# A change to a kernel

A Trainium2 kernel in raw Bass. Each change is traced through the code before it is run; then its result is given, and at the end why.

## The inputs

From the reference program:

~~~python
D_MODEL = 1024
BATCH = 1
SEQ = 128
DEPTH = 2
DEC_BATCH = 1
DEC_SEQ = 512
PAST_LEN = 128
GRID_W = 64
EPS = 1e-6
F_MIN = 1e-20
CHUNK = 64
H_A = 8
DK_A = 128
DV_A = D_MODEL // H_A
F_A = H_A * DK_A
DVT_A = H_A * DV_A
HGRN_IN = F_A + DVT_A + F_A + F_A + DVT_A
H_B = 4
DK_B = D_MODEL // 2 // H_B
DV_B = D_MODEL // H_B
KT_B = H_B * DK_B
DVT_B = H_B * DV_B
QKV_B = 2 * KT_B + DVT_B
GLA_RANK = 16
GATE_NORM = 16.0
CONV_K = 3
GLA_IN = QKV_B + DVT_B + 2 * GLA_RANK
P_HEADS = 8
N_KEYS = 128
N_EXPERTS = N_KEYS * N_KEYS
P_TOPK = 16
P_QDIM = 256
P_HALF = P_QDIM // 2
PEER_CHUNK = 128
N_A = (DEPTH + 1) // 2
N_B = DEPTH // 2
kernel_name = "hybrid_hgrn2_gla_peer_diffusion_step"
f32 = jnp.float32
_drawn_inputs = setup_inputs
def setup_inputs(seed: int = 0) -> dict:
    key = jax.random.key(seed)
    ks = jax.random.split(key, 26)
    nrm = lambda k, shape, s: jax.random.normal(k, shape, jnp.float32) * s
    return {
        "x_prompt": nrm(ks[0], (BATCH, SEQ, D_MODEL), 1.0),
        "x_sample": nrm(ks[1], (DEC_BATCH, DEC_SEQ, D_MODEL), 1.0),
        "state_hgrn": nrm(ks[2], (DEC_BATCH, N_A, 2, H_A, DK_A, DV_A), 0.5),
        "state_gla": nrm(ks[3], (DEC_BATCH, N_B, 2, H_B, DK_B, DV_B), 1.0),
        "c": nrm(ks[4], (DEC_BATCH, D_MODEL), 1.0),
        "c_ctx": nrm(ks[5], (D_MODEL,), 1.0),
        "ada_w": nrm(ks[6], (DEPTH, D_MODEL, 6 * D_MODEL), 0.5 * D_MODEL ** -0.5),
        "ada_b": nrm(ks[7], (DEPTH, 6 * D_MODEL), 0.02),
        "norm1_w": 1.0 + nrm(ks[8], (DEPTH, D_MODEL), 0.02),
        "norm2_w": 1.0 + nrm(ks[9], (DEPTH, D_MODEL), 0.02),
        "final_norm_w": 1.0 + nrm(ks[10], (D_MODEL,), 0.02),
        "hgrn_w_in": nrm(ks[11], (N_A, D_MODEL, HGRN_IN), D_MODEL ** -0.5),
        "hgrn_lb": nrm(ks[12], (N_A, 2, F_A), 0.5),
        "hgrn_gnorm_w": 1.0 + nrm(ks[13], (N_A, DV_A), 0.02),
        "hgrn_w_out": nrm(ks[14], (N_A, DVT_A, D_MODEL), DVT_A ** -0.5),
        "gla_w_in": nrm(ks[15], (N_B, D_MODEL, GLA_IN), D_MODEL ** -0.5),
        "gla_conv_w": nrm(ks[16], (N_B, CONV_K, CONV_K, QKV_B), 1.0 / CONV_K),
        "gla_w_gate": nrm(ks[17], (N_B, 2, GLA_RANK, KT_B), GLA_RANK ** -0.5),
        "gla_b_gate": nrm(ks[18], (N_B, 2, KT_B), 0.1),
        "gla_gnorm_w": 1.0 + nrm(ks[19], (N_B, DV_B), 0.02),
        "gla_w_out": nrm(ks[20], (N_B, DVT_B, D_MODEL), DVT_B ** -0.5),
        "peer_w_q": nrm(ks[21], (DEPTH, D_MODEL, P_HEADS * P_QDIM), D_MODEL ** -0.5),
        "peer_keys": nrm(ks[22], (DEPTH, P_HEADS, 2, N_KEYS, P_HALF), P_HALF ** -0.5),
        "peer_u": nrm(ks[23], (DEPTH, N_EXPERTS, D_MODEL), D_MODEL ** -0.5),
        "peer_v": nrm(ks[24], (DEPTH, N_EXPERTS, D_MODEL), 0.5),
    }
def setup_inputs(seed=0):
    import zlib
    import numpy as np
    out = dict(_drawn_inputs(seed))
    spreads = {}
    factors = {'state_hgrn': 8.0,
     'state_gla': 5.08,
     'norm2_w': 3.202,
     'final_norm_w': 2.923,
     'hgrn_gnorm_w': 5.205,
     'gla_gnorm_w': 8.0}
    for name, (base, spread) in spreads.items():
        noise = np.random.default_rng([zlib.crc32(name.encode()), seed]).standard_normal(out[name].shape)
        drawn = base * np.exp(spread * noise) if base else spread * noise
        out[name] = __import__('jax').numpy.asarray(drawn.astype(out[name].dtype))
    for name, factor in factors.items():
        out[name] = (out[name] * factor).astype(out[name].dtype)
    return out
~~~

## The kernel

This version passes the check below. Parts that the changes do not touch are left out, as marked.

~~~python
import numpy as np
from contextlib import ExitStack
import concourse.bass as bass
from concourse import mybir
F32 = mybir.dt.float32
F32R = mybir.dt.float32r
BF16 = mybir.dt.bfloat16
U32 = mybir.dt.uint32
U16 = mybir.dt.uint16
I32 = mybir.dt.int32
ALU = mybir.AluOpType
ACT = mybir.ActivationFunctionType
AX = mybir.AxisListType
P = 128
D = 1024
DC = D // P
TS, TC = 512, 128
T = TS + TC
NT = T // P
# ... lines 20 to 22 left out
EPS = 1e-6
# ... lines 24 to 35 left out
RING = 8
VEC = {}
# ... lines 38 to 47 left out
def alone(eng, passed):
    eng.sem_inc(passed, 1)
def halves():
    return [(0, slice(0, HALF)), (1, slice(HALF, T))]
def parts():
    return [(0, slice(0, TS)), (1, slice(TS, T))]
class Mixer:
    def __init__(self, kind):
        self.gla = kind == "gla"
        self.heads = 4 if self.gla else 8
        self.dv = D // self.heads
# ... lines 59 to 127 left out
def setup(nc, a, c, x_sp, x_saved):
# ... lines 129 to 132 left out
    with ExitStack() as s:
# ... lines 134 to 151 left out
        sq = [sb(f"sq{i}", [P, T]) for i in range(2)]
# ... lines 153 to 157 left out
        ada_mm, row_out, row_turned, mod_done, iot, sig, rows_z, squared, gathered = (sem(n) for n in
# ... lines 159 to 180 left out
        def _(pool):
# ... lines 182 to 199 left out
            for k in range(1, DC):
                pool.wait_ge(squared, k + 1)
# ... lines 202 to 222 left out
        def _(dve):
# ... lines 224 to 263 left out
            NCB = NB // P
            def add_bias(n):
                l, at = n // NBL, n % NBL * NCB
                bias = c["vec"][:, VEC["ada_b"] + 48 * l + at:VEC["ada_b"] + 48 * l + at + NCB]
                dve.wait_ge(row_turned, n + 1)
                nc.vector.tensor_tensor(c["mod"][:, l, at:at + NCB, :], pc[n % 2][:, :, :],
                                        bias.unsqueeze(2).to_broadcast([P, NCB, 2]), ALU.add).then_inc(mod_done, 1)
# ... lines 271 to 283 left out
        def _(act):
# ... lines 285 to 297 left out
            def square(k):
                if k >= 3:
                    act.wait_ge(gathered, k - 2)
                act.activation(sq[k % 2][:, :] if k else c["acc"][:, :], xT[:, k, :], ACT.Square).then_inc(squared, 1)
# ... lines 302 to 319 left out
                    last = nc.tensor.transpose(pt[g % 2][:, 0, :], rows[:, g, :], c["ident"][:, :])
# ... lines 321 to 352 left out
class Norm:
# ... lines 354 to 356 left out
        self.spread = [spread_s[:, t, :] for t in range(NT - 1)] + [spread_c]
        self.by = [spread_s.rearrange("p t n -> p (t n)"), spread_c]
        self.w0 = VEC["norm2" if which else "norm1"] + 8 * layer
        self.sh, self.sc = 24 * which, 24 * which + 8
        self.inv = c["inv"][:, 0:NT]
        self.summed, self.inverted, self.rooted, self.spread_done, self.y_done, self.hi_done, self.lo_done = (
            sem(n) for n in ("n_summed", "n_inverted", "n_rooted", "n_spread_done", "n_y_done", "n_hi_done",
                             "n_lo_done"))
    def tensor(self, pe):
# ... lines 366 to 369 left out
        last.then_inc(self.summed, 1)
        pe.wait_ge(self.rooted, 1)
        for t in range(NT):
            last = nc.tensor.matmul(self.spread[t], self.inv[:, t:t + 1].to_broadcast([P, P]), c["ident"][:, :],
                                    start=True, stop=True)
        last.then_inc(self.spread_done, 1)
    def root(self, act):
        act.wait_ge(self.inverted, 1)
        act.activation(self.inv, self.inv, ACT.Sqrt).then_inc(self.rooted, 1)
    def high(self, act, k):
        act.wait_ge(self.y_done, k + 1)
        for v, cols in parts():
            last = act.activation(self.h_hi[:, k, cols], self.y[k % 3][:, cols], ACT.Identity,
                                  bias=self.c["mod"][:, self.layer, self.sh + k, v:v + 1])
        last.then_inc(self.hi_done, 1)
    def vector(self, dve):
        nc, c = self.nc, self.c
        dve.wait_ge(self.summed, 1)
# ... lines 388 to 390 left out
        dve.drain().then_inc(self.inverted, 1)
# ... lines 392 to 418 left out
        for i, cols in halves():
# ... lines 420 to 430 left out
def mixer(nc, a, c, mx, h_hi, h_lo, weights, out, layer, x_saved):
    oT = c["x"]
    NV, DV, NCH, TURNS, H = mx.nv, mx.dv, mx.nch, mx.turns, mx.heads
    w_in = a["gla_w_in" if mx.gla else "hgrn_w_in"][0].rearrange("(k p) n -> p k n", p=P)
    s0 = a["state_gla" if mx.gla else "state_hgrn"][0, 0]
    s_new = out[3 if mx.gla else 2][0, 0]
    w_out = a["gla_w_out" if mx.gla else "hgrn_w_out"][0].rearrange("(k p) n -> p k n", p=P)
    gw = VEC["gla_g" if mx.gla else "hgrn_g"]
    w_raw, w_hi, w_lo = weights
    L, E = len(mx.late), len(mx.early)
    KEY_TURNS = [(g, [(g + n, d, t) for n, (d, t) in enumerate(tiles)]) for g, tiles in (
        (0, [(0, 0), (0, 1), (0, 2), (0, 3)]), (4, [(0, 4), (1, 0), (1, 1), (1, 2)]), (8, [(1, 3), (1, 4)]))]
    VALUES = NT * NV
    VALUE_TURNS = [list(range(n, min(n + 4, VALUES))) for n in range(0, VALUES, 4)]
    NG = len(KEY_TURNS) + len(VALUE_TURNS)
    KVR = 4 // NV
    WITH_STATE = [(0, 0), (0, 1), (0, 2), (0, 4), (1, 3), (1, 2), (1, 1), (1, 4)]
    tag = "gla" if mx.gla else "hgrn"
    UNIT_G = 1.0 / 16.0 if mx.gla else 1.0
    STEPS = [1, 2, 4, 8, 16, 32, 64]
    FINE_AT = [5 * P + n * NF * FINE for n in range(2)] + [8 * P + n * NF * FINE for n in range(3)]
    with ExitStack() as s:
        sb = lambda n, sh, dt=F32: s.enter_context(nc.sbuf_tensor(f"{n}_{tag}", sh, dt))
        sem = stage_semaphores(nc, s, f"_{tag}")
        ps = lambda n, sh: s.enter_context(nc.psum_tensor(f"{n}_{tag}", sh, F32))
        zc = sb("zc", [P, 2, T])
        k2 = sb("k2", [P, 2, T]) if mx.gla else None
# ... lines 458 to 461 left out
        v = sb("v", [P, NV, T])
        og = sb("og", [P, NV, T])
# ... lines 464 to 467 left out
        S = sb("S", [P, 2, NT, DV])
        pp = [ps(f"pp{i}", [P, 512]) for i in range(2)]
        pS = ps("pS", [P, 12 * P])
        pT = ps("pT", [P, 4, P])
        pX = ps("pX", [P, 4, P])
        pO = ps("pO", [P, 4, P])
# ... lines 474 to 484 stand in the diff
        kept = [sem(f"kept{d}") for d in range(2)]
        w_loaded = [sem(f"w_loaded{i}") for i in range(2)]
        if mx.gla:
            wg = sb("wg", [P, 2, P])
            lowT = sb("lowT", [P, T])
            wg_in, wg_zero, conv_done, v_ready, sig_done, kd_done, ln_done, logs_done = (sem(n) for n in (
                "wg_in", "wg_zero", "conv_done", "v_ready", "sig_done", "kd_done", "ln_done", "logs_done"))
        block = s.enter_context(nc.Block())
# ... lines 493 to 499 stand in the diff
        per_buf = [len([j for j in range(NCH) if j % 2 == b]) for b in range(2)]
        early_buf = [len([j for j in range(L, NCH) if j % 2 == b]) for b in range(2)]
        ODD = NCH % 2
# ... lines 503 to 505 left out
        def column(h, j):
            _, col0, step = mx.chunks[j]
            return h * step + (col0 + (step if j >= L else 0))
# ... lines 509 to 514 left out
        def w_out_made(b):
            return (H - 1) * NCH + (PRE + E + L + b + 1)
        def w_out_loaded(b):
            return loaded_value(H - 1, L - 2 + b) + 16
        def turn_of(j):
            return j
        def halves_done(h, turn, i):
            return h * (2 * TURNS) + (2 * (PRE + TURNS - L + turn) + i + 1)
        def before(h, j):
            if j >= 2 and not (isinstance(h, int) and h == -1 and j - 2 < L):
                return 0, j - 2
            if isinstance(h, int) and h == -1:
# ... lines 527 to 564 left out
        def out_slot(t):
            if t < 3:
                return (pO, pX, pT)[t][:, 0:NV, :]
            first = (0, 8 * P)[t - 3]
            return pS[:, first:first + NV * P].rearrange("p (v t) -> p v t", t=P)
        def tap_ap(h, y, x, tap0):
            n = 3 * y + x
            first = (VEC["conv"] + 16 * n if n < 8 else VEC["conv8"]) + tap0[0]
            return c["vec"][:, bass.ds(h * tap0[1] + first, 1)]
        @block.sync
        def _(sp):
# ... lines 576 to 585 left out
            def head(h, final):
                sp.wait_ge(o_done, h * NT + 1)
                alone(sp, sp_passed)
                sp.wait_ge(s_out, h * 32 + 32)
                sp.dma_start(S[:, 0, 0, :], s0[0][bass.ds(h, 1)].rearrange("o p v -> p (o v)")).then_inc(s_in, 16)
                sp.dma_start(S[:, 1, 3, :], s0[1][bass.ds(h, 1)].rearrange("o p v -> p (o v)")).then_inc(s_in, 16)
# ... lines 592 to 598 left out
                if final:
                    for b in range(2):
                        sp.wait_ge(*lo_done(h, L - 2 + b))
# ... lines 602 to 606 left out
                for d in range(2):
                    sp.dma_start(s_new[d][bass.ds(h, 1)].rearrange("o p v -> p (o v)"), S[:, d, 4, :]) \
                        .then_inc(s_out, 16)
            sp.sem_inc(s_out, 32)
# ... lines 611 to 621 left out
            sp.wait_ge(s_out, 32 * H + 32)
        @block.gpsimd
        def _(pool):
            def lo(h, j):
                pool.wait_ge(w_hi_done, chunks_done(h, j))
                b = j % 2
                pool.tensor_tensor(w_lo[b][:, :, :], w_raw[b][:, :, :], w_hi[b][:, :, :].bitcast(F32),
                                   ALU.subtract).then_inc(lo_done(h, j)[0], 1)
            def head(h, final):
                for n in range(NV):
                    pool.wait_ge(gate_in, h * NV + (n + 1))
                    pool.tensor_tensor(og[:, n, :], og[:, n, :], sig_og, ALU.mult).then_inc(gate_done, 1)
# ... lines 634 to 658 left out
        def _(act):
# ... lines 660 to 672 left out
            def copy(dst, turn, h, func=ACT.Copy, bias=None, which=BOTH):
                for i in which:
                    cols = halves()[i][1]
# ... lines 676 to 679 left out
                    act.activation(dst[:, cols], pp[i][:, 0:HALF], func, **kw).then_inc(copied, 1)
            def value_chunk(h, n, which=BOTH):
                for i in which:
                    cols = halves()[i][1]
# ... lines 684 to 686 left out
                    act.activation(zc[:, n, cols], pp[i][:, 0:HALF], ACT.Copy).then_inc(copied, 1)
# ... lines 688 to 701 left out
            def decays(h):
# ... lines 703 to 713 left out
                act.activation(zc[:, 1, :], zc[:, 0, :], ACT.Sigmoid).then_inc(q_sig_done, 1)
                act.drain()
                alone(act, act_passed)
                for d in range(2):
                    oml, lb = (c[n][:, bass.ds(h + 8 * d, 1)] for n in ("oml", "lb"))
                    act.activation(f2[:, d, :], g2[:, d, :], ACT.Identity, scale=oml, bias=lb)
                act.drain().then_inc(f_ready, 1)
                for d in range(2):
                    act.activation(run[:, 1 + 2 * d, :], run[:, 1 + 2 * d, :], ACT.Identity,
                                   scale=c["oml"][:, bass.ds(h + 8 * d, 1)])
                act.drain().then_inc(qk_ready, 1)
            def decay_exp(h):
                act.wait_ge(logs_done, h + 1)
                act.activation(f2[:, :, :], g2[:, :, :], ACT.Exp, scale=UNIT_G).then_inc(f_ready, 1)
# ... lines 728 to 732 left out
            def turned_copies(h, g0, groups):
                for i, (first, n) in enumerate(groups):
                    g = g0 + i
                    act.wait_ge(turned, h * NG + (g + 1))
                    act.activation(tt[:, first:first + n, :], turned_bank(g)[:, 0:n, :], ACT.Copy).then_inc(turned_out, 1)
            def turned_keys(h):
                turned_copies(h, 0, [(first, len(tiles)) for first, tiles in KEY_TURNS])
            def turned_values(h):
                turned_copies(h, len(KEY_TURNS), [(10 + tiles[0], len(tiles)) for tiles in VALUE_TURNS])
            def output_gates(h, n, final, which=BOTH):
                if 0 in which:
                    if n:
                        act.wait_ge(gate_done, h * NV + n)
                    elif not (isinstance(h, int) and h == 0):
                        act.wait_ge(gated, h)
                for i in which:
                    cols = halves()[i][1]
                    act.wait_ge(proj, halves_done(h, NV + n, i))
                    act.activation(sig_og[:, cols], pp[i][:, 0:HALF], ACT.Sigmoid)
                    last = act.activation(og[:, n, cols], pp[i][:, 0:HALF], ACT.Copy)
                    last.then_inc(copied, 1)
                if 1 in which:
                    act.drain().then_inc(gate_in, 1)
                    next_hi(h, NV + n, final)
            def squares(h):
                act.drain()
                for n in range(NV):
# ... lines 760 to 768 stand in the diff
                if mx.gla:
                    convolved = [k2[:, 0, :], k2[:, 1, :], v[:, 0, :], v[:, 1, :]]
                    def sig(j):
# ... lines 772 to 779 left out
                    act.activation(kd, run[:, 1, :], ACT.Copy, scale=2.0).then_inc(kd_done, 1)
# ... lines 781 to 783 left out
                    value_chunk(h, 1, (0,))
                    keep(h, 2, 4)
                    value_chunk(h, 1, (1,))
                    next_hi(h, 1, final)
# ... lines 788 to 798 stand in the diff
                    if not final:
                        early(h, 0)
                    turned_values(h)
                    if not final:
# ... lines 803 to 806 left out
                else:
# ... lines 808 to 815 left out
                        early(h, 0, (0,))
                    if not first_of(h):
                        roots(h - 1)
                    keep(h, 5, 7)
# ... lines 820 to 827 stand in the diff
                        early(h, 2)
                        decays(h + 1)
                for t in range(NT):
                    act.wait_ge(o_done, h * NT + (1 + t + 1))
                    act.activation(oT[:, bass.ds(h * NV, NV), t * P:(t + 1) * P], out_slot(t), ACT.Copy) \
                        .then_inc(o_out, 1)
                    if t == 2 and mx.gla and not final:
                        decay_exp(h + 1)
                squares(h)
                if final:
                    for b in range(2):
                        act.wait_ge(w_loaded[b], w_out_loaded(b))
                        act.wait_ge(proj, halves_done(h, L - 2 + b, 1))
                        act.activation(w_hi[b][:, :, :], w_raw[b][:, :, :], ACT.Copy).then_inc(w_hi_done, 1)
                    roots(h)
            act.sem_inc(o_out, 1)
            nm.root(act)
            if mx.gla:
                act.wait_ge(w_loaded[0], 16)
                act.activation(w_hi[0][:, :, :], w_raw[0][:, :, :], ACT.Copy).then_inc(w_hi_done, 1)
            else:
                hi(-1, L)
            for k in range(DC):
                nm.high(act, k)
                if k == 2 and not mx.gla:
                    hi(-1, L + 1)
            act.wait_ge(x_saved, 16 * layer + 16)
            if mx.gla:
                for i, cols in halves():
                    act.wait_ge(proj, i + 1)
                    act.activation(lowT[:, cols], pp[i][:, 0:HALF], ACT.Copy).then_inc(copied, 1)
                hi(-1, L)
                hi(-1, L + 1)
# ... lines 861 to 863 left out
            if mx.gla:
# ... lines 865 to 870 left out
        def _(dve):
# ... lines 872 to 876 left out
            def conv(h, j0, half):
# ... lines 878 to 883 left out
                for y, x in taps[4 * half:4 * half + 4]:
                    r0, r1 = max(0, 1 - y), min(ROWS, ROWS + 1 - y)
                    w0, w1 = max(0, 1 - x), min(GRID_W, GRID_W + 1 - x)
                    for j in pair:
# ... lines 888 to 890 left out
                        if y == 1:
                            u0, u1 = TS + max(0, 1 - x), TS + min(TC, TC + 1 - x)
                            nc.vector.scalar_tensor_tensor(dst[:, u0:u1], zsl[:, u0 + x - 1:u1 + x - 1],
                                                           tap_ap(h, y, x, where[j]), dst[:, u0:u1], ALU.mult, ALU.add)
                        nc.vector.scalar_tensor_tensor(
                            gd[:, r0:r1, w0:w1], gz[:, r0 + y - 1:r1 + y - 1, w0 + x - 1:w1 + x - 1],
                            tap_ap(h, y, x, where[j]), gd[:, r0:r1, w0:w1], ALU.mult, ALU.add)
# ... lines 898 to 905 left out
            def lo(h, j, final):
                if j < L or not final:
                    b = j % 2
                    dve.wait_ge(w_hi_done, chunks_done(h, j))
                    nc.vector.tensor_sub(w_lo[b][:, :, :], w_raw[b][:, :, :], w_hi[b][:, :, :].bitcast(F32)) \
                        .then_inc(lo_dve, 1)
            def head(h, final):
                def silu(j):
                    dve.wait_ge(sig_done, h * 4 + (j + 1))
                    return nc.vector.scalar_tensor_tensor(dests[j], convolved[j], scales[j], g2[:, j % 2, :],
                                                          ALU.mult, ALU.mult)
# ... lines 917 to 919 left out
                def gate(h):
                    dve.wait_ge(squared, h * NV + NV)
                    dve.wait_ge(gate_done, h * NV + NV)
                    alone(dve, dve_passed)
                    for n in range(NV):
                        o = oT[:, bass.ds(h * NV + n, 1), :].rearrange("p o t -> p (o t)")
                        last = nc.vector.scalar_tensor_tensor(o, o, c["vec"][:, gw + n:gw + n + 1], og[:, n, :],
# ... lines 927 to 939 stand in the diff
                        pairs = tots[s][:, :, :].rearrange("p d (n h) -> p d n h", h=2)
                        nc.vector.tensor_mul(tots[s + 1][:, :, :], pairs[:, :, :, 0], pairs[:, :, :, 1])
                        for d in range(2):
                            dve.wait_ge(kept[d], h * len(STEPS) + (s + 1))
# ... lines 944 to 946 left out
                dve.wait_ge(o_done, h * NT + 1)
                if mx.gla:
# ... lines 949 to 952 left out
                    decayed_queries()
                    double(0, 2)
                    lo(h, 2, final)
                    if not first:
# ... lines 957 to 969 stand in the diff
                    dve.drain().then_inc(v_ready, 1)
                else:
                    dve.wait_ge(q_sig_done, h + 1)
                    nc.vector.tensor_mul(q, zc[:, 0, :], zc[:, 1, :])
# ... lines 974 to 979 left out
                    double(0, 1)
                    lo(h, 2, final)
                    if not first:
# ... lines 983 to 992 stand in the diff
                    fine = pS[:, FINE_AT[t0]:FINE_AT[t1 - 1] + NF * FINE].rearrange("p (t l j) -> p t l j", l=NF, j=FINE)
                    nc.vector.tensor_mul(fm[:, t0:t1], fine, c["fine_mask"][:, :, :].unsqueeze(1)
                                         .to_broadcast([P, t1 - t0, NF, FINE]))
                dve.drain()
                nc.vector.tensor_reduce(near[:, :, :], fm.rearrange("p t l j -> p t j l"), AX.X, ALU.add)
                dve.drain()
                nc.vector.tensor_copy(am[:, :, :].rearrange("p t (b j) -> p t b j", j=FINE),
                                      near[:, :, :].unsqueeze(2).to_broadcast([P, NT, P // FINE, FINE]))
                dve.drain()
                nc.vector.copy_predicated(am[:, :, :].rearrange("p t j -> p (t j)"),
                                          c["coarse_mask"][:, :, :].rearrange("p t j -> p (t j)").bitcast(U16),
                                          pS[:, 0:NT * P]).then_inc(masked, 1)
                dve.wait_ge(s_in, h * 32 + 32)
                for i, (d, t) in enumerate(WITH_STATE):
                    dve.wait_ge(kv, h * 8 + (i // KVR + 1) * KVR)
                    r = (i % KVR) * NV
                    update = (pX, pO)[i // KVR % 2][:, r:r + NV, :].rearrange("p a b -> p (a b)")
                    if t == NT - 1:
                        nc.vector.tensor_copy(S[:, d, t, :], update)
                    else:
                        nxt = t + 1 if d == 0 else t - 1
                        nc.vector.scalar_tensor_tensor(S[:, d, nxt, :], S[:, d, t, :], ebl[:, d, t:t + 1],
                                                       update, ALU.mult, ALU.add)
# ... lines 1016 to 1021 stand in the diff
                    dve.wait_ge(w_hi_done, chunks_done(h + 1, 0))
                    nc.vector.tensor_sub(w_lo[0][:, :, :], w_raw[0][:, :, :], w_hi[0][:, :, :].bitcast(F32)) \
                        .then_inc(lo_first, 1)
                if mx.gla and not final:
                    dve.wait_ge(copied, halves_done(h, L + 1, 1))
# ... lines 1027 to 1030 left out
            if mx.gla:
                dve.wait_ge(copied, halves_done(-1, L + 1, 1))
# ... lines 1033 to 1040 left out
        def _(pe):
            pe.sem_inc(o_done, 1)
            def free(h, turn, i):
                if not (isinstance(h, int) and h == -1 and PRE == 0 and turn == L):
                    pe.wait_ge(copied, halves_done(h, turn - 1, i))
            def project(h, j):
                pe.wait_ge(*lo_done(h, j))
                for i, cols in halves():
                    free(h, j, i)
                    split_product(nc, pp[i][:, 0:HALF], w_hi[j % 2], w_lo[j % 2], h_hi, h_lo, cols).then_inc(proj, 1)
            def project_early(h, j0):
                for j in range(j0, NCH):
                    project(h, j)
                if mx.gla:
                    pe.wait_ge(wg_in, h * 32 + 64)
                    for d in range(2):
                        for i, cols in halves():
                            free(h, NCH + d, i)
                            nc.tensor.matmul(pp[i][:, 0:HALF], wg[96:128, d, :], lowT[96:128, cols],
# ... lines 1060 to 1081 stand in the diff
                    for r, src in enumerate(tiles):
                        last = nc.tensor.transpose(turned_bank(g)[:, r, :], src, c["ident"][:, :])
                    last.then_inc(turned, 1)
                def turn_values():
                    if mx.gla:
                        pe.wait_ge(v_ready, h + 1)
                    for i, tiles in enumerate(VALUE_TURNS):
                        turn(len(KEY_TURNS) + i, [v[:, n % NV, n // NV * P:(n // NV + 1) * P] for n in tiles])
                def level_scores(t, l):
                    if l < 3:
                        blocks = ([(64 * b, 64 - 64 * b, 64) for b in range(2)], [(64 * b, 64 * b, 64) for b in range(2)],
                                  [(32 * b, 32 * b, 32) for b in range(4)])[l]
                        for r, col, n in blocks:
                            nc.tensor.matmul(pS[r:r + n, t * P + col:t * P + col + n], ex[:, 1, l, t * P + r:t * P + r + n],
# ... lines 1096 to 1098 left out
                def near_scores(t, slot, keys, queries):
                    at = FINE_AT[t] + slot * FINE
                    for r in range(0, P, FINE):
                        tok = slice(t * P + r, t * P + r + FINE)
                        last = nc.tensor.matmul(pS[r:r + FINE, at:at + FINE], keys[:, tok], queries[:, tok],
                                                start=True, stop=True)
                    return last
                pe.wait_ge(o_out, h * NT + 1)
                for d in range(2):
                    pe.wait_ge(run_at[d], h * (len(STEPS) + 1) + (len(STEPS) + 1))
                for g, (first, tiles) in enumerate(KEY_TURNS):
                    turn(g, [run[:, 1 + 2 * d, t * P:(t + 1) * P] for _, d, t in tiles])
                if not mx.gla:
# ... lines 1112 to 1124 stand in the diff
                for t in range(NT):
                    last = near_scores(t, NF - 1, kd, q)
                last.then_inc(att, 1)
                if mx.gla:
                    turn_values()
                pe.wait_ge(turned_out, h * NG + NG)
                for i, (d, t) in enumerate(WITH_STATE):
                    if i >= 2 * KVR and i % KVR == 0:
                        pe.wait_ge(s_done, h * 8 + (i - KVR))
                    r = (i % KVR) * NV
                    nc.tensor.matmul((pX, pO)[i // KVR % 2][:, r:r + NV, :], tt[:, d * NT + t, :],
                                     tt[:, 10 + t * NV:10 + t * NV + NV, :], start=True, stop=True).then_inc(kv, 1)
                if not final:
                    project_early(h, L + 1 if mx.gla else L + 2)
                pe.wait_ge(masked, h + 2)
                pe.wait_ge(s_done, h * 8 + 8)
                for t in range(NT):
                    tok = slice(t * P, (t + 1) * P)
                    for vv in range(NV):
                        terms = [(tt[:, 10 + t * NV + vv, :], am[:, t, :])]
                        if t < NT - 1:
                            terms += [(S[:, d, t, vv * P:(vv + 1) * P], run[:, 2 * d, tok]) for d in range(2)]
                        for n, (lhsT, rhs) in enumerate(terms):
                            last = nc.tensor.matmul(out_slot(t)[:, vv, :], lhsT, rhs, start=(n == 0),
                                                    stop=(n == len(terms) - 1))
                    last.then_inc(o_done, 1)
# ... lines 1151 to 1156 stand in the diff
            if mx.gla:
                project(-1, L)
            project_early(-1, L + 1)
            head(0, False)
# ... lines 1161 to 1163 left out
def mix_out(nc, a, c, mx, h_hi, h_lo, weights, x_sp, layer):
    AHEAD = 2
    w_out = a["gla_w_out" if mx.gla else "hgrn_w_out"][0].rearrange("(k p) n -> p k n", p=P)
    w_raw, w_hi, w_lo = weights
    oT = c["x"]
    with ExitStack() as s:
        sb = lambda n, sh, dt=F32: s.enter_context(nc.sbuf_tensor(f"{n}_mo{layer}", sh, dt))
        sem = stage_semaphores(nc, s, f"_mo{layer}")
        ps = lambda n, sh: s.enter_context(nc.psum_tensor(f"{n}_mo{layer}", sh, F32))
        x = sb("x", [P, DC, T])
        sq = sb("sq", [P, DC, T])
        pp = [[ps(f"pp{j}_{i}", [P, 512]) for i in range(2)] for j in range(AHEAD)]
        hi_done, lo_done, w_hi_done, w_lo_done, proj, added, x_ready, squared, x_in = (sem(n) for n in (
            "hi_done", "lo_done", "w_hi_done", "w_lo_done", "proj", "added", "x_ready", "squared", "x_in"))
# ... lines 1178 to 1195 left out
        def _(act):
# ... lines 1197 to 1200 left out
            def square(k):
                act.wait_ge(x_ready, k + 1)
                act.activation(sq[:, k, :] if k else c["acc"][:, :], c["x"][:, k, :], ACT.Square).then_inc(squared, 1)
# ... lines 1204 to 1234 left out
        def _(dve):
# ... lines 1236 to 1239 left out
            def gather(k):
                dve.wait_ge(squared, k + 1)
# ... lines 1242 to 1258 left out
def retrieve(nc, a, c, h_hi, h_lo, chosen, layer):
# ... lines 1260 to 1263 left out
    with ExitStack() as s:
        sb = lambda n, sh, dt=F32: s.enter_context(nc.sbuf_tensor(f"{n}_re{layer}", sh, dt))
        sem = stage_semaphores(nc, s, f"_re{layer}")
        ps = lambda n, sh: s.enter_context(nc.psum_tensor(f"{n}_re{layer}", sh, F32))
# ... lines 1268 to 1282 left out
        pS = [ps(f"pS{i}", [P, 8, P]) for i in range(2)]
# ... lines 1284 to 1288 left out
        dve_passed = sem("dve_passed")
# ... lines 1290 to 1304 left out
        nm = Norm(nc, c, h_hi, h_lo, layer, 1, sem, y, pS[0][:, 0, 0:NT], pS[1][:, 0:4, :], pS[1][:, 4, :])
# ... lines 1306 to 1343 left out
        def _(act):
# ... lines 1345 to 1350 left out
            def copies(h, b):
# ... lines 1352 to 1354 left out
                for i, cols in halves():
                    act.wait_ge(proj, h * 4 + (4 + 2 * b + i + 1))
                    act.activation(qT[b][:, cols], pq[i][:, 0:HALF], ACT.Copy).then_inc(q_out, 1)
# ... lines 1358 to 1396 left out
        def _(pe):
# ... lines 1398 to 1400 left out
            def project(h, b, turns=True):
                pe.wait_ge(k_loaded[b], h * 16 + 16)
                pe.wait_ge(k_out, h * 2 + (1 + b))
                nc.tensor.transpose(pk[:, :], kraw[b][:, :], c["ident"][:, :]).then_inc(k_turned, 1)
                pe.wait_ge(w_lo_done, h * 2 + (2 + b + 1))
                for i, cols in halves():
                    if i == 1 and turns:
                        turn_row(h - 1, b)
                    pe.wait_ge(q_out, h * 4 + (1 + 2 * b + i))
                    split_product(nc, pq[i][:, 0:HALF], w_hi[b], w_lo[b], h_hi, h_lo, cols).then_inc(proj, 1)
# ... lines 1411 to 1420 left out
            nc.tensor.transpose(pk[:, :], kraw[0][:, :], c["ident"][:, :]).then_inc(k_turned, 1)
# ... lines 1422 to 1454 left out
        def _(dve):
# ... lines 1456 to 1470 left out
            with dve.Fori(0, PH) as h:
# ... lines 1472 to 1476 left out
                for rows, n, at in ((slice(0, 4), 16, 0), (slice(4, 8), 4, 64), (slice(8, 16), 1, 80)):
                    r = rows.stop - rows.start
                    first = top[:, 0, :, rows].unsqueeze(3).to_broadcast([P, NT, r, n])
# ... lines 1480 to 1490 left out
            if later:
                dve.wait_ge(mod_done, 2 * PH)
                bias = c["vec"][:, VEC["ada_b"] + 48 * (layer + 1):VEC["ada_b"] + 48 * (layer + 2)]
# ... lines 1494 to 1496 left out
def route(nc, c, chosen, gates_dram, ctx_index, ctx_gate, layer):
    UNIT = 8
    RING = 4
# ... lines 1500 to 1504 left out
    with ExitStack() as s:
        sb = lambda n, sh, dt=F32: s.enter_context(nc.sbuf_tensor(f"{n}_ro{layer}", sh, dt))
        sem = stage_semaphores(nc, s, f"_ro{layer}")
        ps = lambda n, sh: s.enter_context(nc.psum_tensor(f"{n}_ro{layer}", sh, F32))
# ... lines 1509 to 1526 left out
        first = [sb(f"first{i}", [P, UNIT, P]) for i in range(RING)]
# ... lines 1528 to 1532 left out
        iot, iota_up, sub_done, exp_done, ranked, gated, tr, tr_out, spread, taken, collected, found_out, keyed = (
            sem(n) for n in ("iot", "iota_up", "sub_done", "exp_done", "ranked", "gated", "tr", "tr_out", "spread",
# ... lines 1535 to 1546 left out
        def _(pool):
# ... lines 1548 to 1550 left out
            with pool.Fori(0, PER // RING) as i:
                for b in range(RING):
                    pool.wait_ge(first_hot, i * RING + (b + 1))
                    gate = gateT[:, bass.ds(i * (RING * UNIT) + b * UNIT, UNIT)]
                    pool.tensor_tensor(first[b][:, :, :], first[b][:, :, :],
                                       gate.unsqueeze(2).to_broadcast([P, UNIT, P]), ALU.mult).then_inc(weighed, 1)
        @block.vector
        def _(dve):
# ... lines 1559 to 1584 left out
            dve.drain().then_inc(gated, 1)
            def look_up(g):
                t0, t1 = groups[g]
                for n in range(LOOK):
# ... lines 1589 to 1591 left out
                    dve.wait_ge(spread, g * LOOK + n + 1)
                    if n >= 4:
                        dve.wait_ge(collected, g * LOOK + n - 3)
                    nc.vector.scalar_tensor_tensor(picked[n % 4][:, 0:t1 - t0], rankT[:, l, t0:t1], float(r),
                                                   bb[n % 2][:, 0:t1 - t0], ALU.is_equal, ALU.mult).then_inc(taken, 1)
# ... lines 1597 to 1600 left out
            with dve.Fori(0, PER // RING) as i:
                for b in range(RING):
                    dve.wait_ge(mm, i * RING + (b + 1))
                    hots(first[b], 0, i, b).then_inc(first_hot, 1)
# ... lines 1605 to 1620 left out
        def _(pe):
            pe.sem_inc(mm, RING)
            def turn(dst, src):
                return nc.tensor.transpose(dst, src, c["ident"][:, :])
# ... lines 1625 to 1642 left out
            pe.wait_ge(gated, 1)
# ... lines 1644 to 1647 left out
            def look_up(g):
                t0, t1 = groups[g]
                w = slice(0, t1 - t0)
                def spread_key(n):
                    if n >= 2:
                        pe.wait_ge(taken, g * LOOK + n - 1)
                    nc.tensor.matmul(bb[n % 2][:, w], sel[:, n % TOPK, :], keyT[:, n // TOPK, t0:t1],
                                     start=True, stop=True).then_inc(spread, 1)
# ... lines 1656 to 1688 left out
        def _(act):
# ... lines 1690 to 1726 left out
            for n in range(TD // STORE):
# ... lines 1728 to 1730 left out
                with act.Fori(0, PER_STORE // RING) as i:
# ... lines 1732 to 1734 left out
                    for b in range(RING):
# ... lines 1736 to 1738 left out
                        if b == 0:
                            distances(i, n, 1)
                            act.drain()
                            act.activation(second[OWN][:, :, :], second[OWN][:, :, :], ACT.Relu, scale=-1.0,
                                           bias=c["one"][:, 0:1]).then_inc(second_act, 1)
# ... lines 1744 to 1753 left out
def experts(nc, a, c, h_hi, h_lo, x_sp, gates_dram, ctx_index, ctx_gate, layer, x_saved):
# ... lines 1755 to 1761 left out
    with ExitStack() as s:
        sb = lambda n, sh, dt=F32: s.enter_context(nc.sbuf_tensor(f"{n}_ex{layer}", sh, dt))
        sem = stage_semaphores(nc, s, f"_ex{layer}")
        ps = lambda n, sh: s.enter_context(nc.psum_tensor(f"{n}_ex{layer}", sh, F32))
# ... lines 1766 to 1784 left out
        py = [ps(f"py{i}", [P, HALF_D]) for i in range(NB)]
# ... lines 1786 to 1789 left out
        squared, gathered, x_added, h_turned, h_read, row_free, rows_dotted, rows_gelu, rows_done, y_act, y_dve, y_turned = (
            sem(n) for n in ("squared", "gathered", "x_added", "h_turned", "h_read", "row_free", "rows_dotted",
# ... lines 1792 to 1823 left out
        def _(pool):
# ... lines 1825 to 1835 left out
            for k in range(1, DC):
                pool.wait_ge(squared, k + 1)
                if k >= 2:
                    pool.wait_ge(gathered, k - 1)
                pool.tensor_tensor(c["acc"][:, :], c["acc"][:, :], rows[k % 2][:, 0:T], ALU.add).then_inc(gathered, 1)
        @block.scalar
        def _(act):
# ... lines 1843 to 1874 left out
            for k in range(DC):
# ... lines 1876 to 1878 left out
                act.activation(rows[k % 2][:, 0:T] if k else c["acc"][:, :], xT[:, k, :], ACT.Square).then_inc(squared, 1)
        @block.vector
        def _(dve):
# ... lines 1882 to 1892 left out
            def gathered(i, j, of_v):
# ... lines 1894 to 1897 left out
                if of_v:
                    nc.vector.scalar_tensor_tensor(row_acc[g][:, :], rows[j][:, :], factor[:, j:j + 1],
                                                   row_acc[g][:, :], ALU.mult, ALU.add).then_inc(row_free, 1)
                else:
                    nc.vector.tensor_tensor_reduce(rows[j][:, :], rows[j][:, :], h_row[g][:, :], 1.0, 0.0,
                                                   ALU.mult, ALU.add, accum_out=dots[:, j:j + 1]).then_inc(row_free, 1)
# ... lines 1904 to 2012 left out
                last_ = nc.tensor.transpose(pT[:, k, :], u_raw[0][:, k * P:(k + 1) * P], c["ident"][:, :])
# ... lines 2014 to 2033 left out
                    last_ = nc.tensor.transpose(dst, src[:, k * P:(k + 1) * P], c["ident"][:, :])
                last_.then_inc(y_turned, 1)
def finish(nc, c, out):
    with ExitStack() as s:
        sb = lambda n, sh, dt=F32: s.enter_context(nc.sbuf_tensor(f"{n}_fi", sh, dt))
        sem = stage_semaphores(nc, s, f"_fi")
        ps = lambda n, sh: s.enter_context(nc.psum_tensor(f"{n}_fi", sh, F32))
        x, inv = c["x"], c["inv"][:, 0:NT]
# ... lines 2042 to 2044 left out
        weighed, summed, inverted, rooted, tr, out_a, out_d, stored = (sem(n) for n in
# ... lines 2046 to 2056 left out
        def _(pe):
# ... lines 2058 to 2060 left out
            last.then_inc(summed, 1)
# ... lines 2062 to 2070 left out
        def _(act):
            act.wait_ge(inverted, 1)
            act.activation(inv, inv, ACT.Sqrt)
            act.drain().then_inc(rooted, 1)
            for t in range(NT):
                act.wait_ge(tr, 2 * t + 1)
                act.activation(y[:, t, 0:512], pt[2 * t % 4][:, :, :].rearrange("p a b -> p (a b)"), ACT.Copy,
                               scale=inv[:, t:t + 1]).then_inc(out_a, 1)
        @block.vector
        def _(dve):
            def weigh(k):
                w = VEC["final"] + k
                nc.vector.tensor_scalar(x[:, k, :], x[:, k, :], c["vec"][:, w:w + 1], None, ALU.mult).then_inc(weighed, 1)
            weigh(0)
            weigh(1)
            dve.wait_ge(summed, 1)
# ... lines 2087 to 2089 left out
            dve.drain().then_inc(inverted, 1)
            for k in range(2, DC):
                weigh(k)
            dve.wait_ge(rooted, 1)
            for t in range(NT):
                dve.wait_ge(tr, 2 * t + 2)
                nc.vector.tensor_scalar(y[:, t, 512:1024], pt[(2 * t + 1) % 4][:, :, :].rearrange("p a b -> p (a b)"),
                                        inv[:, t:t + 1], None, ALU.mult).then_inc(out_d, 1)
# ... lines 2098 to 2114 left out
~~~

## The check

Each version is built for the chip and then run in the instruction-level simulator with its race detector on. The run must end, and the outputs must be finite and agree with the reference within bounds. A version can fail by a data race, a semaphore race, a deadlock, NaN or inf, wrong values, a read of memory that it has not written, or a refusal by the build. The simulator fills memory that was never written with NaN and refuses most reads of bytes that still belong to an earlier tile. The race detector takes semaphore waits and drains, with what follows from them, as order. Queue order serves between TensorE's matmuls and transposes, except in the row-tile case below; on another engine it does not order a compute instruction's write after an earlier compute instruction's read, whatever the distance. It also counts as data races, when nothing orders them, two engines on one PSUM bank and 32-partition quadrant, reads included; two matmuls from different row tiles of one tiling mode into one bank and quadrant; and two Pool instructions in which different Q7 cores both read or both write the same 16 partitions, the cores being counted from each operand's start partition. A wait on an engine's compute instruction covers its earlier compute instructions. Most reads of SBUF or PSUM bytes last written under another tensor's name are refused, padding included.

## Change 1, to the kernel above

~~~diff
--- before.py
+++ after.py
@@ -474,11 +474,11 @@
         q, kd, f2, ebl = own[:, 0, :], own[:, 1, :], tots[0], tots[len(STEPS)]
         fm = own[:, :, :].rearrange("p a t -> p (a t)")[:, 0:NT * NF * FINE].rearrange("p (t l j) -> p t l j", l=NF, j=FINE)
         (w_hi_done, lo_first, lo_dve, proj, copied, f_ready, qk_ready, turned, turned_out, kv, s_done, att, masked,
-         o_done, o_out, s_in, s_out, gate_in, gate_done, gated, squared, summed, rooted, normed, q_sig_done, sp_passed,
+         o_done, o_out, s_in, s_out, gate_in, gate_done, gated, squared, summed, inverted, rooted, o_spread, normed, q_sig_done, sp_passed,
          act_passed) = (
             sem(n) for n in ("w_hi_done", "lo_first", "lo_dve", "proj", "copied", "f_ready", "qk_ready", "turned",
                              "turned_out", "kv", "s_done", "att", "masked", "o_done", "o_out", "s_in", "s_out",
-                             "gate_in", "gate_done", "gated", "squared", "summed", "rooted", "normed", "q_sig_done", "sp_passed",
+                             "gate_in", "gate_done", "gated", "squared", "summed", "inverted", "rooted", "o_spread", "normed", "q_sig_done", "sp_passed",
                              "act_passed"))
         dve_passed = sem("dve_passed")
         run_at = [sem(f"run_at{d}") for d in range(2)]
@@ -493,7 +493,9 @@
         sig_og = am[:, :, :].rearrange("p t j -> p (t j)")
         scratch = tt[:, :, :].rearrange("p n j -> p (n j)")
         sq = [scratch[:, n * T:(n + 1) * T] for n in range(NV)]
-        root = scratch[:, NV * T:(NV + 1) * T]
+        root = c["inv"][:, 0:NT]
+        spread_at = [pO[:, t, :] for t in range(NT - 1)] + [pS[:, 8 * P:9 * P]]
+        spread_by = [pO[:, :, :].rearrange("p t j -> p (t j)"), pS[:, 8 * P:9 * P]]
         nm = Norm(nc, c, h_hi, h_lo, layer, 0, sem, [ex[:, 0, i, :] for i in range(3)], pO[:, 1, 0:NT], pX[:, :, :],
                   pO[:, 0, :])
         PRE = 1 if mx.gla else 0
@@ -760,9 +762,8 @@
                     act.activation(sq[n], oT[:, bass.ds(h * NV + n, 1), :].rearrange("p o t -> p (o t)"), ACT.Square) \
                         .then_inc(squared, 1)
             def roots(h):
-                act.wait_ge(summed, h + 1)
-                act.activation(root, pS[:, 0:T], ACT.Sqrt, scale=float(D / mx.dv), bias=c["eps"][:, 0:1]) \
-                    .then_inc(rooted, 1)
+                act.wait_ge(inverted, h + 1)
+                act.activation(root, root, ACT.Sqrt).then_inc(rooted, 1)
             def first_of(h):
                 return isinstance(h, int) and h == 0
             def head(h, final):
@@ -788,11 +789,10 @@
                     keep(h, 4, 6)
                     output_gates(h, 0, final, (0,))
                     keep(h, 6, 7)
+                    if not first_of(h):
+                        roots(h - 1)
                     output_gates(h, 0, final, (1,))
                     output_gates(h, 1, final)
-                    if not first_of(h):
-                        roots(h - 1)
-                        act.wait_ge(normed, h)
                     turned_keys(h)
                     sig(2)
                     sig(3)
@@ -820,8 +820,6 @@
                     if not final:
                         early(h, 0, (1,))
                         early(h, 1)
-                    if not first_of(h):
-                        act.wait_ge(normed, h)
                     turned_keys(h)
                     turned_values(h)
                     if not final:
@@ -927,13 +925,18 @@
                                                               ALU.mult, ALU.mult)
                     last.then_inc(gated, 1)
                 def norm(h):
-                    dve.wait_ge(rooted, h + 1)
-                    nc.vector.reciprocal(root, root)
-                    dve.drain()
+                    dve.wait_ge(o_spread, h + 1)
+                    alone(dve, dve_passed)
                     for n in range(NV):
                         o = oT[:, bass.ds(h * NV + n, 1), :].rearrange("p o t -> p (o t)")
-                        last = nc.vector.tensor_mul(o, o, root)
+                        for (_, cols), by in zip(parts(), spread_by):
+                            last = nc.vector.tensor_mul(o[:, cols], o[:, cols], by)
                     last.then_inc(normed, 1)
+                def mean_squares(h):
+                    dve.wait_ge(summed, h + 1)
+                    nc.vector.tensor_scalar(root, pS[:, 0:NT], float(D / mx.dv), EPS, ALU.mult, ALU.add)
+                    dve.drain()
+                    nc.vector.reciprocal(root, root).then_inc(inverted, 1)
                 first = isinstance(h, int) and h == 0
                 def double(s0, s1):
                     for s in range(s0, s1):
@@ -957,13 +960,15 @@
                         gate(h - 1)
                     double(2, 4)
                     lo(h, 3, final)
+                    if not first:
+                        mean_squares(h - 1)
                     double(4, 7)
+                    if not first:
+                        norm(h - 1)
                     lo(h, 4, final)
                     dve.wait_ge(copied, halves_done(h, 1, 1))
                     conv(h, 2, 0)
                     lo(h, 5, final)
-                    if not first:
-                        norm(h - 1)
                     conv(h, 2, 1)
                     silu(2)
                     silu(3)
@@ -983,10 +988,12 @@
                         gate(h - 1)
                     double(1, 3)
                     lo(h, 3, final)
+                    if not first:
+                        mean_squares(h - 1)
                     double(3, 7)
-                    lo(h, 4, final)
                     if not first:
                         norm(h - 1)
+                    lo(h, 4, final)
                 dve.wait_ge(gate_done, h * NV + NV)
                 dve.wait_ge(att, h + 1)
                 for t0, t1 in ((0, 2), (2, NT)):
@@ -1016,6 +1023,7 @@
                     dve.drain().then_inc(s_done, 1)
                 if final:
                     gate(h)
+                    mean_squares(h)
                     norm(h)
                     dve.drain()
                 if ODD and not final:
@@ -1060,22 +1068,32 @@
                                              start=True, stop=True).then_inc(proj, 1)
             def sums(h):
                 pe.wait_ge(squared, h * NV + NV)
-                for c0, c1 in ((0, 512), (512, T)):
+                for t in range(NT):
                     for n in range(NV):
-                        last = nc.tensor.matmul(pS[:, c0:c1], c["ones_d"][:, :], sq[n][:, c0:c1], start=(n == 0),
-                                                stop=(n == NV - 1))
+                        last = nc.tensor.matmul(pS[:, t:t + 1], sq[n][:, t * P:(t + 1) * P], c["ones_d"][:, 0:1],
+                                                start=(n == 0), stop=(n == NV - 1))
                 last.then_inc(summed, 1)
+            def spread(h):
+                pe.wait_ge(rooted, h + 1)
+                for t in range(NT):
+                    last = nc.tensor.matmul(spread_at[t], root[:, t:t + 1].to_broadcast([P, P]), c["ident"][:, :],
+                                            start=True, stop=True)
+                last.then_inc(o_spread, 1)
             def head(h, final):
                 first = isinstance(h, int) and h == 0
                 for j in range(L):
                     project(h, j)
-                    if j == 1 and not first:
+                    if j == 0 and not first:
                         pe.wait_ge(o_out, h * NT + 1)
                         sums(h - 1)
+                    if j == 2 and not first:
+                        spread(h - 1)
                 if not final:
                     project(h, L)
-                    if not mx.gla:
-                        project(h, L + 1)
+                if not mx.gla and not first:
+                    spread(h - 1)
+                if not final and not mx.gla:
+                    project(h, L + 1)
                 def turn(g, tiles):
                     if g >= 2:
                         pe.wait_ge(turned_out, h * NG + (g - 1))
@@ -1112,13 +1130,13 @@
                     turn_values()
                 for d in range(2):
                     pe.wait_ge(kept[d], h * len(STEPS) + len(STEPS))
-                if not first:
-                    pe.wait_ge(rooted, h)
                 if mx.gla:
                     pe.wait_ge(kd_done, h + 1)
                 for l in range(3):
                     for t in range(NT):
                         level_scores(t, l)
+                if not first:
+                    pe.wait_ge(normed, h)
                 for l in range(3, NL):
                     for t in range(NT):
                         level_scores(t, l)
@@ -1151,6 +1169,7 @@
                 if final:
                     pe.wait_ge(o_out, h * NT + NT + 1)
                     sums(h)
+                    spread(h)
             nm.tensor(pe)
             pe.wait_ge(lo_dve, 1)
             first_product(nc, pe, nm, pp, w_hi[L % 2 if PRE == 0 else 0], w_lo[L % 2 if PRE == 0 else 0], proj)
~~~

### Trace

1. Hunk by hunk.
 - Semaphores: `inverted` and `o_spread` are added.
 - Aliases: `root` moves from scratch in `tt` to `c["inv"][:, 0:NT]`. `spread_at`/`spread_by` name the whole pO bank and `pS[:, 8P:9P]`.
 - ACT `roots` waits `inverted` and takes Sqrt in place. In GLA it moves ahead of `output_gates(h, 0, final, (1,))`. Both ACT waits on `normed` go.
 - DVE: `norm` multiplies by PSUM and `mean_squares` is new. Both are placed anew in GLA and HGRN, and in the final head `mean_squares` is put before `norm`.
 - PE: `sums` yields five columns in `pS[:, 0:5]`, `spread` is new, and the wait on `rooted` before the levels becomes a wait on `normed` after the l<3 levels.

2. Values and shapes. In `sums`, for t=0, lhsT is `sq[n][:, 0:128]` and rhs is `c["ones_d"][:, 0:1]`, so the output is [128,1] with tokens on partitions. Both operands are those of the old matmul, swapped. `D / mx.dv` rescales, EPS is added, then reciprocal and Sqrt give the inverse root.
 - `spread` multiplies the broadcast column by ident: out[m, n] = root[n]. Norm uses the same form.
 - `parts()` gives 0:512 and 512:640, matching [P,512] of pO and [P,128] of pS. Each `tensor_mul` has one PSUM input, as the Trainium skill on PSUM allows for VectorE.

3. Do the accumulation bits break, since the five columns share bank 0? By the Trainium skill on PSUM, `first_mm` clears bits, not data. For NV=2 the order is t0 n0 start, t0 n1 add, t1 n0 start. Each column finishes before the next start, so earlier sums stay intact. The four `spread` matmuls in pO are single ones.

4. How often does `spread(h-1)` run per head? HGRN has NV=1, value turn 0 and gate turn NV+n=1, with `early` from L, so L=2. Its `j == 2` branch never fires and the explicit branch does, once. GLA has value turns 0 and 1 and gate turns 2 and 3, so L=4. It fires at j=2 only. `o_spread` thus rises by one per head and reaches h before `norm(h-1)` passes its wait for h.

5. Root's bytes in `c["inv"]`. DVE writes at `mean_squares(h-1)` after `summed` ≥ h. PE issued `sums(h-1)` after `spread(h-2)`, so that wait covers the older read of root, and `spread` had waited on ACT's Sqrt. For h=1 the earlier user is `nm.tensor`, also ahead on PE. DVE drains between `tensor_scalar` and `reciprocal`. `inverted` orders ACT, and `rooted` orders PE.

6. PSUM before `spread`. Could ACT still be copying `out_slot(0)` (pO) or `out_slot(4)` (pS from 8P)? `pe.wait_ge(o_out, h * NT + 1)` before `sums` counts the initial increment plus all NT copies of earlier heads. For h=1 that is 6. The final head waits `h * NT + NT + 1`. Both banks are free.

7. PSUM after `spread`. DVE reads pO and pS bank 2 (1024..1535) in `norm`.
 - The l<3 levels write pS 0..639, in banks 0 and 1. Bank 0 was read by `mean_squares`, which precedes `inverted`, `rooted` and `spread` itself.
 - Fine levels start at 5P and 8P, the latter in bank 2. `pe.wait_ge(normed, h)` stands before l=3, and the counted `tensor_mul` covers the earlier ones.
 - The kv matmuls into pO come later still.
 - The key transposes, and HGRN's value transposes, come before this wait and go to `turned_bank(g)`, whose line is left out. If it includes pO there is a conflict. The printed wait `g - 1` from g ≥ 2 shows two banks, but not which two. No printed line shows pO among them.

8. The removed ACT waits on `normed`. They kept `turned_keys` (in GLA, `turned_values` behind it) from overwriting root inside `tt`, and root no longer lives there. Does `tt` still have a reader in `sq`? PE's `sums(h-1)` reads it, and `turned_keys` waits `turned`, incremented by later PE transposes. That wait covers the sums.

9. DVE neighbours. `norm` reads oT written by `gate(h-1)` on the same engine, and the old `drain` after reciprocal is gone. The new `dve.drain()` inside `mean_squares` lies between gate and norm in GLA, HGRN and the final head, so the read is ordered. Moving `norm` out from between `conv(h, 2, 0)` and `conv(h, 2, 1)` takes away a drain. The first head has no norm there and runs the same conv pair, so conv cannot depend on it. `squared` orders ACT's reads of oT before gate and norm rewrite it.

10. Deadlock in GLA, h=1.
 - PE: project 0, sums, project 1, project 2, spread (needs `rooted`), project 3.
 - ACT: value chunks, keeps, `output_gates` half 0 (needs project 2 half 0, issued before spread), `keep(h, 6, 7)`, `roots`.
 - DVE: `lo(h, 3)`, `mean_squares`, `double(4, 7)`, `norm`.
 - `lo(h, 3)` needs the hi chunk that `next_hi(h, 1)` makes, which ACT issues earlier. `mean_squares` needs only `summed`. keep(6) may need doubling steps, and those stand after `mean_squares` and before the blocking `norm`; the last needs `kept` 7, which ACT gives before `roots`. `norm` then gets `o_spread`. No wait in this circle points at project 3 or `lo(h, 4)`.

11. Deadlock in HGRN, h=1. PE projects 0, sums, 1 and 2 (=L), then spreads. ACT may wait for project L half 0 in `early(h, 0, (0,))`, already ahead of spread, then runs `roots`. DVE reaches `mean_squares` after `double(1, 3)` and `lo(h, 3)`, whose hi comes from turn 1. `double(3, 7)` may wait for keeps 5 and 6, which follow `roots`; `roots` needs only `inverted`, already given. PE's project L+1 needs `lo(h, 3)`, done. `lo(h, 4)`, now after norm, feeds project 4, issued later. No cycle.

12. Final head. ACT does squares, the w_out hi copies, then `roots(h)`. PE does sums then spread. DVE does gate, `mean_squares`, `norm`, `drain`. Each waits only on something issued before the other side's block. Counts are H each for `inverted`, `rooted`, `o_spread` and `normed`.

13. Weighing. The riskiest new access is DVE reading pO and pS bank 2 while PE moves on; `pe.wait_ge(normed, h)` before the fine levels closes it for pS and for kv, leaving the unprinted `turned_bank` as the residue. Next would come a wait cycle over the new round trip, which steps 10 to 12 did not find. The forecast is a pass.

Verdict before the run: it passes the check (chance of passing: 80 in 100).

### Result

The version failed with a data race.

~~~text
PsumBankConflict: PSUM bank conflict (core 0): PE WRITE(pS_hgrn) and the earlier DVE READ(pS_hgrn) both use PSUM bank 4, partitions 0-31, and nothing orders them: the earlier instruction is DVE instruction #173 and engine PE is only synchronized with DVE instructions through #171.
Prior Instruction I-1694 : DVE TensorTensor out=[dt.float32@x_set:R[DVE_tmp_1699][[5120, 128], [1, 128]]] in=[dt.float32@x_set:R[DVE_tmp_1699][[5120, 128], [1, 128]], dt.float32@pS_hgrn_set+1024:[[1536, 128], [1, 128]]] op=AluOpType.mult  update:S[normed_hgrn]++1
Current Instruction I-2824 :  PE Matmult out=[dt.float32@pS_hgrn_set+1024:[[1536, 32], [1, 32]]] in=[dt.float32@ex_hgrn_set+2176:[[8960, 128], [1, 32]], dt.float32@ex_hgrn_set+6656:[[8960, 128], [1, 32]]] start_tensor_calc=True stop_tensor_calc=True tile_size=(128, 32) tile_position=(0, 0) 
~~~

## Trying a fix

DVE #173 is the last `tensor_mul` of `norm(h - 1)`, reading `pS[:, 8 * P:9 * P]`, element 1024, bank 4. The PE operands at 2176 and 6656 in rows of 8960 are 3 * 640 + 256 and that plus 4480: level 3, t=2, which writes the same 1024. `pe.wait_ge(normed, h)` is printed just before that level, but it is never built. PE's `head` sets `first` at its top, then `for g, (first, tiles) in enumerate(KEY_TURNS)` rebinds it to 0, 4 and 8. With 8, `if not first` is false in every head, so step 7 relied on an absent wait. The removed `rooted` wait sat behind the same dead guard; the change made the guard matter. A repair can keep the flag intact. Not rebinding it revives the wait for both mixers; no other printed `first` test follows such a rebinding.

~~~diff
--- before.py
+++ after.py
@@ -1125,5 +1125,5 @@
                 for d in range(2):
                     pe.wait_ge(run_at[d], h * (len(STEPS) + 1) + (len(STEPS) + 1))
-                for g, (first, tiles) in enumerate(KEY_TURNS):
+                for g, (_, tiles) in enumerate(KEY_TURNS):
                     turn(g, [run[:, 1 + 2 * d, t * P:(t + 1) * P] for _, d, t in tiles])
                 if not mx.gla:
~~~

The guard now follows the head: head 0 skips the wait and later heads wait for `normed` to reach h, which orders the bank 4 read before the fine levels. The wait is new to PE, so a cycle is the main risk; `norm` needs `o_spread` and the doubling steps, all fed by work ahead of the levels. The GLA mixer has not been exercised, and the left-out `turned_bank` could still hide a conflict there. Chance of passing: 86 in 100.

The patched version passed the check.

The pass confirms that the rebound flag was the fault, and that the revived wait closes no cycle in either mixer; the patched version was not run on a chip. It cures the fault: PE now really waits for `normed` before the fine levels, and no part of the change is given up. PE's freedom to run those levels during `norm` goes, as the change intended. The reading of `ex` as seven levels of 640 rests on left-out lines.

## Why change 1 failed

The rule is from the check and the Trainium skill's PSUM page: two engines on one PSUM bank and quadrant need an order between them, even when one of them only reads.

Before the change, ACT waited for `normed` before `turned_keys`, and PE's `turn(2, ...)` waits for `turned_out`, so the order reached PE through ACT. The change removed that ACT wait.

A chip would be exposed too: the page says a TensorE write and VectorE read on one bank and quadrant at once raise `PSUM_COLLISION` and corrupt reads, and the bytes may be overwritten first.

The trace in hindsight. Step 7 went wrong: "`pe.wait_ge(normed, h)` stands before l=3" took the printed wait as emitted, without evaluating its guard at that point.

Step 7's remark that the kv matmuls into pO "come later still" leaned on the same missing wait. In HGRN no printed wait of the failing version orders `norm`'s read of pO before them; the run stopped at the fine levels and did not report that pair.

Step 8 asked only what the removed ACT waits did for `tt`. It missed that they also passed `normed` on to PE through `turned_out`. Step 13 repeats the false closure. The uses of `first` before the loop, for `sums` and `spread`, were read rightly. The deadlock steps are not contradicted: the patched version emits the wait and passes.

To carry over. When a kernel change relies on a guarded wait, evaluate the guard at that very point, looking for loop targets in the same function that rebind its name. When a wait on another engine is removed, list the orders it carried onward through later semaphores.
